# A change to a kernel

A Trainium2 kernel in Tile. Each change is traced through the code before it is run; then its result is given, and at the end why.

## The inputs

From the reference program:

~~~python
D_MODEL = 1024
BATCH = 1
SEQ = 1024
DEPTH = 2
N_MIXERS = 2
N_LAYERS_A = (DEPTH + N_MIXERS - 1) // N_MIXERS
N_LAYERS_B = DEPTH // N_MIXERS
LRU_WIDTH = D_MODEL
LRU_HEADS = 4
LRU_HEAD_DIM = LRU_WIDTH // LRU_HEADS
CONV_WIDTH = 4
LRU_C = 8.0
MIN_RAD = 0.9
MAX_RAD = 0.999
POOL_WINDOWS = (2, 4, 8, 16)
POOL_GROUPS = len(POOL_WINDOWS)
POOL_GROUP_DIM = D_MODEL // POOL_GROUPS
D_FF = 4 * D_MODEL
N_MOD = 6
EPS = 1e-6
kernel_name = "hybrid_rglru_multiscale_pool_adaln"
_drawn_inputs = setup_inputs
def setup_inputs(seed: int = 0) -> dict:
    key = jax.random.key(seed)
    ks = jax.random.split(key, 26)
    f32 = jnp.float32
    nrm = lambda k, shape, s: (jax.random.normal(k, shape, f32) * s)
    d, w, hd, na, nb = D_MODEL, LRU_WIDTH, LRU_HEAD_DIM, N_LAYERS_A, N_LAYERS_B
    rad = jnp.sqrt(jax.random.uniform(ks[15], (na, w), f32, MIN_RAD ** 2, MAX_RAD ** 2))
    return {
        "x": nrm(ks[0], (BATCH, SEQ, d), 1.0),
        "c": nrm(ks[1], (BATCH, d), 1.0),
        "w_mod": nrm(ks[2], (DEPTH, d, N_MOD * d), 0.5 * d ** -0.5),
        "b_mod": nrm(ks[3], (DEPTH, N_MOD * d), 0.02),
        "norm_mix_g": 1.0 + nrm(ks[4], (DEPTH, d), 0.05),
        "norm_ffn_g": 1.0 + nrm(ks[5], (DEPTH, d), 0.05),
        "lru_w_y": nrm(ks[6], (na, d, w), d ** -0.5),
        "lru_b_y": nrm(ks[7], (na, w), 0.02),
        "lru_w_in": nrm(ks[8], (na, d, w), d ** -0.5),
        "lru_b_in": nrm(ks[9], (na, w), 0.02),
        "lru_conv_w": nrm(ks[10], (na, CONV_WIDTH, w), CONV_WIDTH ** -0.5),
        "lru_conv_b": nrm(ks[11], (na, w), 0.02),
        "lru_w_a": nrm(ks[12], (na, LRU_HEADS, hd, hd), hd ** -0.5),
        "lru_b_a": nrm(ks[13], (na, LRU_HEADS, hd), 0.02),
        "lru_w_x": nrm(ks[14], (na, LRU_HEADS, hd, hd), hd ** -0.5),
        "lru_b_x": nrm(ks[16], (na, LRU_HEADS, hd), 0.02),
        "lru_lambda": jnp.log(rad) - jnp.log1p(-rad),
        "lru_w_out": nrm(ks[17], (na, w, d), w ** -0.5),
        "lru_b_out": nrm(ks[18], (na, d), 0.02),
        "pool_w": nrm(ks[19], (nb, POOL_GROUPS, POOL_GROUP_DIM, POOL_GROUP_DIM), POOL_GROUP_DIM ** -0.5),
        "pool_scale": 1.0 + nrm(ks[20], (nb, d), 0.1),
        "ffn_w1": nrm(ks[21], (DEPTH, d, D_FF), d ** -0.5),
        "ffn_w2": nrm(ks[22], (DEPTH, D_FF, d), D_FF ** -0.5),
        "final_norm_g": 1.0 + nrm(ks[23], (d,), 0.05),
    }
def setup_inputs(seed=0):
    import zlib
    import numpy as np
    out = dict(_drawn_inputs(seed))
    spreads = {}
    factors = {'norm_mix_g': 3.223,
     'lru_b_y': 8.0,
     'lru_b_in': 5.359,
     'lru_conv_b': 5.288,
     'lru_b_a': 8.0,
     'lru_b_x': 8.0,
     'lru_b_out': 8.0,
     'norm_ffn_g': 3.31,
     'pool_scale': 3.232}
    for name, (base, spread) in spreads.items():
        noise = np.random.default_rng([zlib.crc32(name.encode()), seed]).standard_normal(out[name].shape)
        drawn = base * np.exp(spread * noise) if base else spread * noise
        out[name] = __import__('jax').numpy.asarray(drawn.astype(out[name].dtype))
    for name, factor in factors.items():
        out[name] = (out[name] * factor).astype(out[name].dtype)
    return out
~~~

## The kernel

This version passes the check below. Parts that the changes do not touch are left out, as marked.

~~~python
# ... lines 1 to 4 stand in the diff
from concourse.masks import make_identity
from concourse._compat import with_exitstack
F32 = mybir.dt.float32
F32R = mybir.dt.float32r
AF = mybir.ActivationFunctionType
ALU = mybir.AluOpType
P = 128
D = 1024
T = 1024
NB = D // P
H = 512
F = 4 * D
NCH = 8
# ... lines 18 to 20 left out
PAD = 15
W = PAD + H
VECS = (
    ["c"]
    + [f"bmod{i}_{j}" for i in range(2) for j in range(6)]
    + [f"gmix{i}" for i in range(2)]
    + [f"gffn{i}" for i in range(2)]
    + ["by", "bin"]
    + [f"cw{k}" for k in range(4)]
    + ["cb", "ba", "bx", "lam", "bout", "pscale", "gfin"]
)
VCOL = {name: i * NB for i, name in enumerate(VECS)}
@with_exitstack
def trunk_kernel(ctx, tc, xT, vecs, wmod, w_k, w_in, w_y, w_g, w_out, w_p, w1, w2, outT):
# ... lines 35 to 48 stand in the diff
        return ps_mm.tile([P, H], F32, tag="mm", name="mm")
    def small_ps():
        return ps_sm.tile([P, H], F32, tag="sm", name="sm")
    vec = const.tile([P, len(VECS) * NB], F32, name="vec")
    nc.sync.dma_start(vec, vecs)
# ... lines 54 to 66 stand in the diff
    mod_raw, k_raw = {}, []
# ... lines 68 to 89 stand in the diff
    ones = const.tile([P, P], F32, name="ones")
    V.memset(ones, 1.0)
    ones_r = const.tile([P, P], F32R, name="ones_r")
    V.tensor_copy(ones_r, ones)
    eps = const.tile([P, 1], F32, name="eps")
    V.memset(eps, EPS)
    cs = const.tile([P, NB], F32, name="cs")
    with tc.issue_after(S.activation(cs, vcol("c"), AF.Sigmoid).ins):
        S.activation(const.tile([P, 1], F32, name="early"), eps, AF.Sqrt)
    V.tensor_mul(cs, cs, vcol("c"))
    cond = const.tile([P, D], F32, name="cond")
    cond_copy = []
    for n in range(2):
        ps = small_ps()
        dg = tmp("dg").rearrange("p (q i) -> p q i", i=P)
        V.tensor_mul(dg, ident[:, None, :].to_broadcast([P, 4, P]),
                     cs[:, 4 * n:4 * n + 4, None].to_broadcast([P, 4, P]))
        PE.matmul(out=ps, lhsT=ones, rhs=dg, start=True, stop=True)
        cond_copy.append(S.copy(cond[:, n * H:(n + 1) * H], ps))
    rate = [0]
# ... lines 110 to 127 stand in the diff
            mm3(ps, unit, k * P, hh[:, k, :], hl[:, k, :], k == 0, k == NB - 1)
        return ps
    mod = {}
    def mod_tile(i, j):
        return const.tile([P, NB], F32, name=f"mod{i}_{j}")
    def mod_column(m, e, raw):
        V.scalar_tensor_tensor(raw, raw, 1.0, cond, op0=ALU.mult, op1=ALU.mult, accum_out=m[:, e:e + 1])
    def mod_bias(i, j, m):
        V.tensor_add(m, m, vcol(f"bmod{i}_{j}"))
        mod[i, j] = m
    def last_traced(engine):
        return next(i for i in reversed(nc.cur_bb.bb.instructions) if i.engine == engine.engine)
    def mod_steps():
# ... lines 141 to 147 stand in the diff
            mod_bias(i, j, m)
    steps = mod_steps()
    def drip(n):
        for _ in range(n):
            next(steps, None)
    def drip_until(i, j):
        while (i, j) not in mod:
            drip(1)
    def norm_scale(g, m, name):
        a = const.tile([P, NB], F32, name=name)
        V.scalar_tensor_tensor(a, m, 1.0, g, op0=ALU.add, op1=ALU.mult)
        return a
    class SumSq:
        def __init__(self, name, n=H, plan="GGGGGGGG"):
            self.name, self.n, self.plan = name, n, plan
            self.parts = {}
            self.i = 0
        def add(self, xb):
# ... lines 166 to 172 stand in the diff
                a = self.parts[who]
                sq = tmp("sq", self.n)
                S.activation(sq, xb, AF.Square)
                return (G if who == "G" else V).tensor_add(a, a, sq)
    def rstd_bcast(ss, trace=None):
        nq = ss.n // P
        parts = list(ss.parts.values())
        ps = small_ps()
        for q in range(nq):
            for pi, a in enumerate(parts):
                PE.matmul(out=ps[:, q:q + 1], lhsT=a[:, q * P:(q + 1) * P], rhs=ones[:, 0:1],
                          start=(pi == 0), stop=(pi == len(parts) - 1))
        r = mp.tile([P, 4], F32, tag="rstd", name="rstd", bufs=2)
        root = S.activation(r[:, 0:nq], ps[:, 0:nq], AF.Sqrt, bias=eps, scale=1.0 / D)
        V.reciprocal(r[:, 0:nq], r[:, 0:nq])
        rh = mp.tile([P, 4], F32R, tag="rstdh", name="rstdh", bufs=2)[:, 0:nq]
        V.tensor_copy(rh, r[:, 0:nq])
        V.tensor_sub(r[:, 0:nq], r[:, 0:nq], rh.bitcast(F32))
        bc = small_ps()[:, 0:ss.n]
        for i, part in enumerate((rh.bitcast(F32), r[:, 0:nq])):
            dg = tmp("dg", ss.n).bitcast(F32R)
            last = V.tensor_mul(dg.rearrange("p (q i) -> p q i", i=P), ident[:, None, :].to_broadcast([P, nq, P]),
                                part[:, :, None].to_broadcast([P, nq, P]))
            PE.matmul(out=bc, lhsT=ones_r, rhs=dg, start=(i == 0), stop=(i == 1))
        if trace is not None:
            trace[S], trace[V] = root, last
        return bc
    def norm_split(x, bc, a, b, hh, hl, lean=()):
        for k in range(NB):
            t = tmp("nt")
            V.scalar_tensor_tensor(t, x[:, k, :], a[:, k:k + 1], bc, op0=ALU.mult, op1=ALU.mult)
            if k in lean:
                S.activation(t, t, AF.Identity, bias=b[:, k:k + 1])
                S.copy(hh[:, k, :], t)
                G.tensor_sub(hl[:, k, :], t, hh[:, k, :].bitcast(F32))
                continue
            last = (S.activation(hh[:, k, :], t, AF.Identity, bias=b[:, k:k + 1]),
                    V.scalar_tensor_tensor(hl[:, k, :], t, b[:, k:k + 1], hh[:, k, :].bitcast(F32),
                                           op0=ALU.add, op1=ALU.subtract))
# ... lines 212 to 219 stand in the diff
            last = s0.add(x[0][:, k, :])
    a, b = const.tile([P, NB], F32, name="amix0"), mod_tile(0, 0)
    b1 = const.tile([P, NB], F32, name="bmix1")
# ... lines 223 to 229 stand in the diff
        if key not in tail_of:
            tail_of[key] = f(*args, **kw)
        else:
            with tc.issue_after(tail_of[key].ins):
                tail_of[key] = f(*args, **kw)
    def column(dst, j, k, scale, first):
        after(V.tensor_tensor_reduce, mod_raw[j, k], mod_raw[j, k], cond, scale, first,
              op0=ALU.mult, op1=ALU.add, accum_out=dst[:, k:k + 1])
    def bias_of(k):
# ... lines 239 to 259 stand in the diff
            after(G.tensor_sub, *args)
    xn = {}
    def normed(k):
        xn[k] = tmp("xn")
        if k == 0:
            after(V.tensor_mul, xn[k], x[0][:, k, :], bc0)
        else:
            after(G.tensor_mul, xn[k], x[0][:, k, :], bc_sb)
    low = prepare(0)
    after(S.copy, bc_sb, bc0)
    bias_of(0)
    for k in range(3):
        normed(k)
# ... lines 273 to 280 stand in the diff
        after(S.activation, hh[0][:, k, :], xn[k], AF.Identity, bias=bk, scale=ak)
        after(S.activation, xn[k], xn[k], AF.Identity, bias=bk, scale=ak)
        if k + 1 < NB:
            scale_of(k + 1)
        after(V.tensor_sub, hl[0][:, k, :], xn[k], hh[0][:, k, :].bitcast(F32))
        if k == 0:
            for args in prepare(0, 1):
                after(V.tensor_sub, *args)
        if k % 2 == 0 and k < 6:
# ... lines 290 to 306 stand in the diff
        xr = tmp("xr", 3 + H)
        if h == 0:
            V.memset(xr[:, 0:3], 0.0)
        else:
            V.tensor_copy(xr[:, 0:3], edge[:, m, :])
        S.activation(xr[:, 3:], ps, AF.Identity, bias=vcol("bin", m))
        if h == 0:
            V.tensor_copy(edge[:, m, :], xr[:, H:H + 3])
        return xr
    def conv(m, xr, h):
        o = xc[h][:, m, :]
        S.activation(o, xr[:, 3:], AF.Identity, bias=vcol("cb", m), scale=vcol("cw3", m))
        for k in (2, 1, 0):
            if (h, m) in ((0, 5), (0, 7), (1, 6), (1, 7)):
                t = tmp("tap")
                S.activation(t, xr[:, k:k + H], AF.Identity, scale=vcol(f"cw{k}", m))
                G.tensor_add(o, o, t)
            else:
                V.scalar_tensor_tensor(o, xr[:, k:k + H], vcol(f"cw{k}", m), o,
                                       op0=ALU.mult, op1=ALU.add)
    s1 = SumSq("m01", plan="VVVVVVVV")
    for k in range(NB):
        s1.add(x[1][:, k, :])
    xr = [conv_input(m, ps6[m], 0) for m in range(6)]
    taken = last_traced(S)
    xr.append(conv_input(6, proj(uin[6], hh[0], hl[0]), 0))
    bc1 = rstd_bcast(s1)
    xr.append(conv_input(7, proj(uin[7], hh[0], hl[0]), 0))
    for m in range(3):
        conv(m, xr[m], 0)
    with tc.issue_after(taken):
        uin.update({m: split_unit(w_in[m], f"in{m}", G) for m in (0, 1)})
    new_h(1)
    last = norm_split(x[1], bc1, a, b, hh[1], hl[1])
    ps2 = [acc_mm() for _ in range(2)]
    for k in range(NB):
        for m in (6, 7):
            mm3(ps2[m - 6], uin[m], k * P, hh[1][:, k, :], hl[1][:, k, :], k == 0, k == NB - 1)
    for e in last:
        behind.enter_context(tc.issue_after(e.ins))
    for m in range(3, NB):
        conv(m, xr[m], 0)
    for m in (6, 7):
        conv(m, conv_input(m, ps2[m - 6], 1), 1)
    for m in range(6):
        if m > 1:
            uin[m] = split_unit(w_in[m], f"in{m}")
        conv(m, conv_input(m, proj(uin[m], hh[1], hl[1]), 1), 1)
    def sm(name):
        return const.tile([P, NB], F32, name=name)
    z = sm("lz")
    S.activation(z, vcol("lam"), AF.Abs)
    S.activation(z, z, AF.Exp, scale=-1.0)
# ... lines 360 to 364 left out
    s2 = sm("ls2")
    V.tensor_mul(s2, s_, s_)
    po = sm("lpo")
    V.tensor_scalar_mul(po, s2, 1.0 / 17.0)
    for n in (15, 13, 11, 9, 7, 5, 3):
        V.scalar_tensor_tensor(po, po, 1.0 / n, s2, op0=ALU.add, op1=ALU.mult)
    V.scalar_tensor_tensor(po, po, 1.0, s_, op0=ALU.add, op1=ALU.mult)
    mn = sm("lmn")
    V.tensor_scalar_min(mn, vcol("lam"), 0.0)
    coef = sm("coef")
    V.scalar_tensor_tensor(coef, po, -2.0, mn, op0=ALU.mult, op1=ALU.add)
    ncoef = sm("ncoef")
    V.tensor_scalar_mul(ncoef, coef, -LRU_C)
# ... lines 378 to 385 stand in the diff
        rs, gs = [], []
        for mi in range(2):
            b = 2 * hd + mi
            for g in range(2):
                ps = acc_mm()
                for k in range(2):
                    mm3(ps, unit, ((g * 2 + k) * 2 + mi) * P, xch[:, k, :], xcl[:, k, :], k == 0, k == 1)
                t = tmp("gate")
                S.activation(t, ps, AF.Sigmoid, bias=vcol("ba" if g == 0 else "bx", b))
                (rs if g == 0 else gs).append(t)
        aa = []
        for mi in range(2):
            b = 2 * hd + mi
            av = tmp("a")
            S.activation(av, rs[mi], AF.Exp, scale=coef[:, b:b + 1])
            S.activation(rs[mi], rs[mi], AF.Tanh, scale=ncoef[:, b:b + 1])
            aa.append(av)
        for mi in range(2):
            e = tmp("asq")
            G.tensor_mul(e, aa[mi], aa[mi])
            V.scalar_tensor_tensor(rs[mi], e, 1.0, rs[mi], op0=ALU.add, op1=ALU.mult)
        for mi in range(2):
            b = 2 * hd + mi
            S.activation(rs[mi], rs[mi], AF.Sqrt)
            hs = xc[h][:, b, :]
            G.tensor_mul(gs[mi], gs[mi], hs)
            V.tensor_mul(gs[mi], gs[mi], rs[mi])
            V.tensor_tensor_scan(hs, aa[mi], gs[mi], 0.0 if h == 0 else carry[:, b:b + 1],
                                 op0=ALU.mult, op1=ALU.add)
            if h == 0:
                V.tensor_copy(carry[:, b:b + 1], hs[:, H - 1:H])
    def gelu_block(m, unit, h):
        ps = proj(unit, hh[h], hl[h])
        g = tmp("gelu")
        S.activation(g, ps, AF.Gelu_apprx_tanh, bias=vcol("by", m))
# ... lines 421 to 427 stand in the diff
    for hd in range(4):
        rate[0] = min(hd, 1)
        ug = split_unit(w_g[hd], f"g{hd}")
        uy = [split_unit(w_y[m], f"y{m}") for m in (2 * hd, 2 * hd + 1)]
        for h in range(2):
            gates(hd, ug, h)
            for mi in range(2):
                gelu_block(2 * hd + mi, uy[mi], h)
            if hd == 3:
                if h == 1:
                    wo = [split_unit(w_out[m], f"o{m}", G) for m in range(4)]
                split_y(h)
    af = [None, None]
    def ffn_norm(i, h, ss):
        if af[i] is None:
            drip_until(i, 3)
            af[i] = norm_scale(vcol(f"gffn{i}"), mod[i, 4], f"affn{i}")
        bc = rstd_bcast(ss)
        new_h(h)
        norm_split(x[h], bc, af[i], mod[i, 3], hh[h], hl[h], (1, 3, 5))
    drip_until(0, 2)
    gtb = const.tile([P, NB], F32, name="gtb")
    V.tensor_mul(gtb, mod[0, 2], vcol("bout"))
    ss = [SumSq("f00", plan="GVGVGVGV"), SumSq("f01", plan="GVGVGVGV")]
    for m0 in (0, 4):
        if m0:
            wo = [split_unit(w_out[m], f"o{m}") for m in range(m0, m0 + 4)]
        for h in range(2):
            for m in range(m0, m0 + 4):
                ps = proj(wo[m - m0], yh[h], yl[h])
                t = tmp("wo")
                S.activation(t, ps, AF.Identity, bias=gtb[:, m:m + 1], scale=mod[0, 2][:, m:m + 1])
                V.tensor_add(x[h][:, m, :], x[h][:, m, :], t)
# ... lines 461 to 499 stand in the diff
                out_ss.add(xb)
    def f2(i, c, halves, out_ss=None, eng=None, side=iter(())):
        for dp in range(4):
            unit = split_unit(w2[i, c, dp], f"w2_{i}_{c}_{dp}", eng)
            for h in halves:
                f2_block(i, c, unit, dp, h, out_ss)
            next(side, None)
    def once(fn):
        fn()
# ... lines 509 to 520 stand in the diff
        for t in range(win - 1):
            G.memset(icnt[:, g, t:t + 1], 1.0 / (t + 1))
    tail = const.tile([P, NB, PAD], F32, name="tail")
# ... lines 524 to 530 stand in the diff
            bias = mod[1, 0] if scale == 1.0 else bmh
            if h == 0:
                V.memset(hx[:, 0:PAD], 0.0)
            else:
                S.copy(hx[:, 0:PAD], tail[:, k, :])
            S.activation(hx[:, PAD:], t, AF.Identity, bias=bias[:, k:k + 1], scale=scale)
            if h == 0:
                S.copy(tail[:, k, :], hx[:, H:H + PAD])
                if scale != 1.0:
                    S.copy(hx[:, PAD - 1:PAD], hx[:, PAD:PAD + 1])
        def sums(hx, win, eng, work=None):
            cur, n = hx, 0
            step = 1
            while step < win:
                if work is None or 2 * step == win:
                    nxt = tmp("pw", W)
                else:
                    nxt = work[:, step.bit_length() % 2, :]
                eng.tensor_add(nxt[:, n + step:W], cur[:, n + step:W], cur[:, n:W - step])
                cur, n = nxt, n + step
                step *= 2
            return cur[:, PAD:W]
        def finish(k, hx, sm_, win):
            d = tmp("pooled")
            V.scalar_tensor_tensor(d, sm_, 1.0 / win, hx[:, PAD:W], op0=ALU.mult, op1=ALU.subtract)
            if h == 0:
                V.tensor_mul(d[:, 0:16], sm_[:, 0:16], icnt[:, k // 2, :])
                V.tensor_sub(d[:, 0:16], d[:, 0:16], hx[:, PAD:PAD + 16])
            split(k, d)
# ... lines 560 to 569 stand in the diff
            if k < 6:
                hxs[k] = tmp("hx", W)
                normed(k, hxs[k], 0.5 if k < 2 else 1.0)
        ahead(0)
        ahead(1)
        yield
        for k in range(6):
            ahead(k + 2)
            hx = hxs[k]
            if k < 2:
                d = tmp("pooled")
                V.tensor_sub(d, hx[:, PAD - 1:W - 1], hx[:, PAD:W])
                split(k, d)
            else:
                win = WINDOWS[k // 2]
                finish(k, hx, sums(hx, win, V), win)
# ... lines 586 to 588 left out
            if k != 0:
                yield
        pooled[h] = hi, lo
    def pool_mix(h, parts, out_ss):
        ph, pl = parts
        up = [split_unit(w_p[q], f"p{q}", G) for q in range(2)]
        for g in (0, 1, 2, 3):
            for mi in range(2):
                m = 2 * g + mi
                ps = acc_mm()
                for k in range(2):
                    mm3(ps, up[g // 2], (((g % 2) * 2 + k) * 2 + mi) * P, ph[:, 2 * g + k, :],
                        pl[:, 2 * g + k, :], k == 0, k == 1)
                xb = x[h][:, m, :]
                V.scalar_tensor_tensor(xb, ps, gp[:, m:m + 1], xb, op0=ALU.mult, op1=ALU.add)
# ... lines 604 to 610 stand in the diff
    V.tensor_scalar_mul(bmh, mod[1, 0], 0.5)
    gp = const.tile([P, NB], F32, name="gp")
    V.tensor_mul(gp, mod[1, 2], vcol("pscale"))
    f2(0, 6, (0,))
    f1(0, 7, (0,))
    f2(0, 7, (0,), sa)
    side = pool_windows(0, sa)
    f2(0, 6, (1,), eng=G, side=side)
    f1(0, 7, (1,), eng=G, side=side)
    for _ in side:
        pass
    pool_mix(0, pooled[0], qa)
    f2(0, 7, (1,), sb, eng=G, side=once(lambda: ffn_norm(1, 0, qa)))
    side = pool_windows(1, sb)
    f1(1, 0, (0,), eng=G, side=side)
    f2(1, 0, (0,), eng=G, side=side)
    for _ in side:
        pass
    pool_mix(1, pooled[1], qb)
    f1(1, 1, (0,), eng=G, side=once(lambda: ffn_norm(1, 1, qb)))
    f1(1, 0, (1,), eng=G)
# ... lines 632 to 641 stand in the diff
        per = H // n
        for k0 in range(0, NB, per):
            o = tmp("o").rearrange("p (k t) -> p k t", k=per)
            for k in range(k0, k0 + per):
                V.scalar_tensor_tensor(o[:, k - k0, :], x[h][:, k, t0:t0 + n], vcol("gfin", k), bc,
                                       op0=ALU.mult, op1=ALU.mult)
            nc.sync.dma_start(osrc[:, k0:k0 + per, h * H + t0:h * H + t0 + n], o)
    def last_chunk(h, t0, n, plan, side=iter(())):
        s = SumSq(f"o{h}{t0}", n, plan)
        for dp in range(4):
            f2_block(1, 7, units[dp], dp, h, s, t0, n)
# ... lines 653 to 668 stand in the diff
    sb = last_chunk(1, 0, n1, "VVVVVVVV", once(lambda: final_norm(rstd_bcast(sa), 0, 0, H)))
    sc = last_chunk(1, n1, H - n1, "VVVVVVVX", mid_norm())
    final_norm(rstd_bcast(sc), 1, n1, H - n1)
def _layout(inputs):
    import numpy as np
    a = {k: np.asarray(v) for k, v in inputs.items()}
    cols = []
    def vec(v):
        cols.append(np.asarray(v).reshape(NB, P).T)
    vec(a["c"])
    for i in range(2):
        for j in range(6):
            vec(a["b_mod"][i, j * D:(j + 1) * D])
# ... lines 682 to 688 left out
        vec(a["lru_conv_w"][0, k])
    for n in ("lru_conv_b", "lru_b_a", "lru_b_x", "lru_lambda", "lru_b_out", "pool_scale", "final_norm_g"):
        vec(a[n])
    def by_block(w):
        k, n = w.shape
        return w.reshape(k // P, P, n // P, P).transpose(2, 1, 0, 3).reshape(n // P, P, k)
    wm = a["w_mod"]
# ... lines 696 to 701 stand in the diff
        "vecs": np.concatenate(cols, axis=1),
        "wmod": wm.reshape(2, D, 6, NB, P).transpose(0, 2, 3, 4, 1),
        "w_k": w_k,
        "w_in": by_block(a["lru_w_in"][0]),
        "w_y": by_block(a["lru_w_y"][0]),
        "w_g": heads.reshape(2, 4, 2, P, 256).transpose(1, 3, 0, 2, 4).reshape(4, P, D),
# ... lines 708 to 714 stand in the diff
    import concourse.bacc as bacc
    from concourse.bass_utils import run_bass_kernel_spmd
    nc = bacc.Bacc("TRN2", target_bir_lowering=False, num_devices=1, dynamic_dma_scratch_size=1024)
    arrays, args = {}, []
    for name, v in _layout(inputs).items():
        v = np.ascontiguousarray(v)
        arrays[f"in_{name}"] = v
        args.append(nc.dram_tensor(f"in_{name}", v.shape, mybir.dt.from_np(v.dtype), kind="ExternalInput").ap())
    out = nc.dram_tensor("outT", (D, T), F32, kind="ExternalOutput").ap()
# ... lines 724 to 726 left out
    return np.ascontiguousarray(np.asarray(r.results[0]["outT"]).T)[None]
~~~

## The check

Each version is built for the chip and then run in the instruction-level simulator with its race detector on. The run must end, and the outputs must be finite and agree with the reference within bounds. A version can fail by a data race, a semaphore race, a deadlock, NaN or inf, wrong values, a read of memory that it has not written, or a refusal by the build. The simulator fills memory that was never written with NaN and refuses most reads of bytes that still belong to an earlier tile. Tile gives a tile its slot at its first write; tiles of one tag take their slots in the order in which the code first writes them, while other ready work may be reordered; a deadlock over slots is found when the kernel is built.

## Change 1, to the kernel above

~~~diff
--- before.py
+++ after.py
@@ -1,4 +1,6 @@
+import itertools
 from contextlib import ExitStack, nullcontext
+from functools import partial
 import concourse.bass as bass
 import concourse.tile as tile
 from concourse import mybir
@@ -35,14 +37,24 @@
     nc = tc.nc
     V, S, G, PE = nc.vector, nc.scalar, nc.gpsimd, nc.tensor
     const = ctx.enter_context(tc.tile_pool(name="const", bufs=1))
-    slots = ctx.enter_context(tc.tile_pool(name="slots", bufs=8))
-    wpool = ctx.enter_context(tc.tile_pool(name="wpool", bufs=4))
-    tp = ctx.enter_context(tc.tile_pool(name="tp", bufs=11))
+    slots = ctx.enter_context(tc.tile_pool(name="slots", bufs=19))
+    rawp = ctx.enter_context(tc.tile_pool(name="rawp", bufs=3))
+    wpool = ctx.enter_context(tc.tile_pool(name="wpool", bufs=8))
+    tp = ctx.enter_context(tc.tile_pool(name="tp", bufs=8))
     mp = ctx.enter_context(tc.tile_pool(name="mp", bufs=1))
     ps_mm = ctx.enter_context(tc.tile_pool(name="ps_mm", bufs=6, space=bass.MemoryType.PSUM))
     ps_sm = ctx.enter_context(tc.tile_pool(name="ps_sm", bufs=2, space=bass.MemoryType.PSUM))
-    def slot(name, dt=F32):
-        return slots.tile([P, NB, H], dt, tag="slot", name=name)
+    def slot(name, shape=(4, H), dt=F32):
+        return slots.tile([P, *shape], dt, tag="slot", name=name)
+    class Blocks:
+        def __init__(self, name, dt=F32):
+            self.tiles = [slot(f"{name}_{i}", dt=dt) for i in range(2)]
+        def __getitem__(self, at):
+            p, k, t = at
+            if isinstance(k, int):
+                return self.tiles[k // 4][p, k % 4, t]
+            assert k.start // 4 == (k.stop - 1) // 4
+            return self.tiles[k.start // 4][p, k.start % 4:(k.stop - 1) % 4 + 1, t]
     def tmp(name, n=H):
         return tp.tile([P, W], F32, tag="t", name=name)[:, 0:n]
     def acc_mm():
@@ -54,13 +66,13 @@
     def vcol(name, b=None):
         c0 = VCOL[name]
         return vec[:, c0:c0 + NB] if b is None else vec[:, c0 + b:c0 + b + 1]
-    x = [slot("xa"), slot("xb")]
+    x = [Blocks("xa"), Blocks("xb")]
     xsrc = xT.rearrange("(b p) t -> p b t", p=P)
     def load_x(h):
         for q in range(4):
             nc.sync.dma_start(x[h][:, 2 * q:2 * q + 2, :], xsrc[:, 2 * q:2 * q + 2, h * H:(h + 1) * H])
     def load(src, name):
-        raw = wpool.tile([P, D], F32, tag="raw", name="raw_" + name)
+        raw = rawp.tile([P, D + 256], F32, tag="raw", name="raw_" + name)[:, 0:D]
         nc.sync.dma_start(raw, src)
         return raw
     load_x(0)
@@ -68,22 +80,21 @@
     def piece(r, q, part):
         n = r.shape[-1] // (2 if q == 0 else 1)
         return part * n, part * n + n
-    mw = [slots.tile([P, 4, D], F32, tag="slot", name=f"mw{q}") for q in range(4)]
+    mw = [slot(f"mw{e}", (2, D)) for e in range(NB)]
     for what in "0w1w23w45w67":
         if what == "w":
             q = len(k_raw)
-            if q % 2 == 0:
-                r2 = mp.tile([P, 2, H], F32, tag="m4", name=f"kr{q}", bufs=2)
-            r1 = wpool.tile([P, D], F32, tag="raw", name=f"raw_k{q}")
-            k_raw.append((r1, r2[:, q % 2, :]))
+            r2 = tmp(f"kr{q}")
+            r1 = rawp.tile([P, D + 256], F32, tag="raw", name=f"raw_k{q}")[:, 0:D]
+            k_raw.append((r1, r2))
             for part in range(2 if q == 0 else 1):
-                for r, c0 in ((r1, 0), (r2[:, q % 2, :], D)):
+                for r, c0 in ((r1, 0), (r2, D)):
                     lo, hi = piece(r, q, part)
                     nc.sync.dma_start(r[:, lo:hi], w_k[q, :, c0 + lo:c0 + hi])
         else:
             e = int(what)
             for j in (1, 0):
-                mod_raw[j, e] = mw[e // 2][:, 2 * (e % 2) + j, :]
+                mod_raw[j, e] = mw[e][:, j, :]
                 nc.sync.dma_start(mod_raw[j, e], wmod[0, j, e])
     ident = const.tile([P, P], F32, name="ident")
     make_identity(nc, ident)
@@ -110,18 +121,21 @@
     def split_unit(src, name, eng=None):
         return split_raw(load(src, name), name, eng)
     def split_raw(raw, name, eng=None):
-        hi = wpool.tile([P, D], F32R, tag="wh", name="wh_" + name)
-        lo = wpool.tile([P, D], F32R, tag="wl", name="wl_" + name)
         drip(rate[0])
-        S.copy(hi, raw)
-        (eng or V).tensor_sub(lo, raw, hi.bitcast(F32))
-        return hi, lo
+        return [split_part(raw[:, c:c + H], f"{name}_{c}", eng) for c in (0, H)]
+    def split_tile(name):
+        return wpool.tile([P, 2, H], F32R, tag="w", name="w_" + name)
+    def split_part(raw, name, eng=None):
+        w, n = split_tile(name), raw.shape[-1]
+        S.copy(w[:, 0, 0:n], raw)
+        (eng or V).tensor_sub(w[:, 1, 0:n], raw, w[:, 0, 0:n].bitcast(F32))
+        return w
     def mm3(ps, unit, col, rh, rl, first, last):
-        hi, lo = unit
-        wh = hi[:, col:col + P]
+        w, c = unit[col // H], col % H
+        wh = w[:, 0, c:c + P]
         PE.matmul(out=ps, lhsT=wh, rhs=rh, start=first, stop=False)
         PE.matmul(out=ps, lhsT=wh, rhs=rl, start=False, stop=False)
-        PE.matmul(out=ps, lhsT=lo[:, col:col + P], rhs=rh, start=False, stop=last)
+        PE.matmul(out=ps, lhsT=w[:, 1, c:c + P], rhs=rh, start=False, stop=last)
     def proj(unit, hh, hl):
         ps = acc_mm()
         for k in range(NB):
@@ -141,7 +155,7 @@
         for i, j in [(0, 2), (0, 4), (0, 3), (0, 5)] + [(1, j) for j in (1, 0, 2, 4, 3, 5)]:
             m = mod_tile(i, j)
             for e in range(NB):
-                raw = wpool.tile([P, D], F32, tag="raw", name=f"mb{i}_{j}_{e}")
+                raw = rawp.tile([P, D + 256], F32, tag="raw", name=f"mb{i}_{j}_{e}")[:, 0:D]
                 nc.sync.dma_start(raw, wmod[i, j, e])
                 mod_column(m, e, raw)
                 yield
@@ -166,7 +180,7 @@
             who = self.plan[self.i]
             self.i += 1
             if who not in self.parts:
-                a = mp.tile([P, H], F32, tag="ssq", name=f"ssq{self.name}{who}", bufs=3)[:, 0:self.n]
+                a = tmp(f"ssq{self.name}{who}", self.n)
                 self.parts[who] = a
                 S.activation(a, xb, AF.Square)
             else:
@@ -212,8 +226,8 @@
         return last
     hh, hl = [None, None], [None, None]
     def new_h(h):
-        hh[h] = slot(f"hh{h}", F32R)
-        hl[h] = slot(f"hl{h}", F32R)
+        hh[h] = Blocks(f"hh{h}", F32R)
+        hl[h] = Blocks(f"hl{h}", F32R)
     s0 = SumSq("m00", plan="VVVVVVVV")
     for k in range(NB):
         with tc.issue_after(cond_copy[k >= 6].ins) if k in (4, 6) else nullcontext():
@@ -223,7 +237,7 @@
     V.scalar_tensor_tensor(b1, vcol("bmod0_1"), 1.0, vcol("gmix0"), op0=ALU.add, op1=ALU.mult)
     new_h(0)
     ps6 = [acc_mm() for _ in range(6)]
-    k2 = slots.tile([P, 4, 2, H], F32R, tag="slot", name="k2")
+    k2 = [slot(f"k2_{i}", (2, 2, H), F32R) for i in range(2)]
     tail_of = {}
     def after(f, *args, **kw):
         key = f.__self__
@@ -239,21 +253,23 @@
         column(b, 0, k, 1.0, vcol("bmod0_0", k))
     def scale_of(k):
         column(a, 1, k, vcol("gmix0", k), b1[:, k:k + 1])
-    bc_sb = mp.tile([P, H], F32, tag="ssq", name="bc_sb", bufs=3)
+    bc_sb = tmp("bc_sb")
     tail_of[V] = last
     scale_of(0)
     bc0 = rstd_bcast(s0, tail_of)
     parts = []
     def prepare(q, part=0):
         if part == 0:
-            parts.append([(wpool.tile([P, D], F32R, tag="wh", name=f"wh_k{q}"),
-                           wpool.tile([P, D], F32R, tag="wl", name=f"wl_k{q}")),
-                          (k2[:, q, 0, :], k2[:, q, 1, :])])
+            parts.append([split_tile(f"k{q}_0"), split_tile(f"k{q}_1"), k2[q // 2][:, q % 2, :, :]])
         low = []
-        for (h_, l_), r_ in zip(parts[q], k_raw[q]):
-            c = slice(*piece(r_, q, part))
-            after(S.copy, h_[:, c], r_[:, c])
-            low.append((l_[:, c], r_[:, c], h_[:, c].bitcast(F32)))
+        def split(w, c, r):
+            after(S.copy, w[:, 0, c], r)
+            low.append((w[:, 1, c], r, w[:, 0, c].bitcast(F32)))
+        r1, r2 = k_raw[q]
+        for i in ((part,) if q == 0 else (0, 1)):
+            split(parts[q][i], slice(0, H), r1[:, i * H:(i + 1) * H])
+        c = slice(*piece(r2, q, part))
+        split(parts[q][2], c, r2[:, c])
         if q == 0:
             return low
         for args in low:
@@ -273,8 +289,8 @@
     for args in low:
         after(V.tensor_sub, *args)
     for k in range(NB):
-        q, c0 = k // 2, (k % 2) * H
-        (hi, lo), (hi2, lo2) = parts[q]
+        q, odd = k // 2, k % 2
+        w1_, w2_ = parts[q][odd], parts[q][2]
         ak, bk = a[:, k:k + 1], b[:, k:k + 1]
         if k > 0:
             bias_of(k)
@@ -290,17 +306,17 @@
             prepare(k // 2 + 1)
         if k + 3 < NB:
             normed(k + 3)
-        for wt, wt2, r in ((hi, hi2, hh), (hi, hi2, hl), (lo, lo2, hh)):
+        for low, r in ((0, hh), (0, hl), (1, hh)):
             for u in range(6):
-                w = wt[:, c0 + u * P:c0 + u * P + P] if u < 4 else wt2[:, c0 // 2 + (u - 4) * P:c0 // 2 + (u - 3) * P]
-                PE.matmul(out=ps6[u], lhsT=w, rhs=r[0][:, k, :],
-                          start=(k == 0 and wt is hi and r is hh), stop=(k == NB - 1 and wt is lo))
+                w, c = (w1_, u * P) if u < 4 else (w2_, odd * 256 + (u - 4) * P)
+                PE.matmul(out=ps6[u], lhsT=w[:, low, c:c + P], rhs=r[0][:, k, :],
+                          start=(k == 0 and low == 0 and r is hh), stop=(k == NB - 1 and low == 1))
     behind = ExitStack()
     for e in (S, V, G):
         behind.enter_context(tc.issue_after(tail_of[e].ins))
     uin = {m: split_unit(w_in[m], f"in{m}") for m in (6, 7)}
     load_x(1)
-    xc = [slot("xca"), slot("xcb")]
+    xc = [Blocks("xca"), Blocks("xcb")]
     edge = const.tile([P, NB, 3], F32, name="edge")
     carry = const.tile([P, NB], F32, name="carry")
     def conv_input(m, ps, h):
@@ -378,8 +394,8 @@
     V.tensor_scalar_mul(coef, coef, LRU_C)
     behind.close()
     def gates(hd, unit, h):
-        xch = mp.tile([P, 2, H], F32R, tag="m4", name="xch", bufs=2)
-        xcl = mp.tile([P, 2, H], F32R, tag="m4", name="xcl", bufs=2)
+        xchl = slot("xchl", (2, 2, H), F32R)
+        xch, xcl = xchl[:, 0, :, :], xchl[:, 1, :, :]
         src = xc[h][:, 2 * hd:2 * hd + 2, :]
         S.copy(xch, src)
         V.tensor_sub(xcl, src, xch.bitcast(F32))
@@ -421,7 +437,7 @@
         V.tensor_mul(xc[h][:, m, :], xc[h][:, m, :], g)
     yh, yl = [None, None], [None, None]
     def split_y(h):
-        yh[h], yl[h] = slot(f"yh{h}", F32R), slot(f"yl{h}", F32R)
+        yh[h], yl[h] = Blocks(f"yh{h}", F32R), Blocks(f"yl{h}", F32R)
         for k in range(NB):
             S.copy(yh[h][:, k, :], xc[h][:, k, :])
             V.tensor_sub(yl[h][:, k, :], xc[h][:, k, :], yh[h][:, k, :].bitcast(F32))
@@ -461,39 +477,133 @@
                 ss[h].add(x[h][:, m, :])
                 if h == 1 and m == 4:
                     ffn_norm(0, 0, ss[0])
-    def f1_block(unit, j, h, u):
+    U = {}
+    SUMS = "t1", "t2", "t3", "t4"
+    def f1_block(unit, j, h, u, fast):
         ps = proj(unit, hh[h], hl[h])
+        jj = j % 2
+        def low(n):
+            return u[n][:, 1, jj, :].bitcast(F32)
+        def put(n, src, eng=V):
+            S.copy(u[n][:, 0, jj, :], src)
+            eng.tensor_sub(u[n][:, 1, jj, :], src, u[n][:, 0, jj, :].bitcast(F32))
         r = tmp("relu")
         S.activation(r, ps, AF.Relu)
-        sq = tmp("usq")
+        if not fast:
+            sq = tmp("usq")
+        else:
+            sq = low({(0, 0): "t2", (1, 0): "t4", (0, 1): "t3"}[j // 2, h]) if (j // 2, h) != (1, 1) else tmp("usq")
         V.scalar_tensor_tensor(sq, ps, 0.0, r, op0=ALU.max, op1=ALU.mult)
-        S.copy(u[:, 0, j, :], sq)
-        V.tensor_sub(u[:, 1, j, :], sq, u[:, 0, j, :].bitcast(F32))
-    U = {}
-    def f1(i, c, halves, by_half=False, eng=None, side=iter(())):
+        if not fast or (j // 2, h) != (0, 1):
+            put((j // 2, h), sq)
+        if fast and (j // 2, h) == (0, 1):
+            V.tensor_sub(low("t2"), sq, low("t2"))
+            put("t1", low("t2"))
+        if fast and (j // 2, h) == (1, 1):
+            t2, t3, t4 = (tmp(n) for n in SUMS[1:])
+            V.tensor_sub(t2, sq, low("t2"))
+            put("t2", t2)
+            V.tensor_sub(t3, sq, low("t3"))
+            put("t3", t3)
+            V.tensor_sub(t4, low("t4"), t2)
+            put("t4", t4)
+    class Ahead:
+        def __init__(self, jobs):
+            self.jobs, self.units = iter(jobs), []
+        def take(self, n=1):
+            self.units += [job() for job in itertools.islice(self.jobs, max(0, n + AHEAD - len(self.units)))]
+            taken, self.units = self.units[:n], self.units[n:]
+            return taken
+    AHEAD = 1
+    def f1_jobs(i, c, eng=None):
+        return [partial(lambda j: split_unit(w1[i, c * 4 + j], f"w1_{i}_{c}_{j}", eng), j) for j in range(4)]
+    def f2_jobs(i, c, eng=None):
+        return [partial(lambda r: f2_weights(i, c, r, eng), r) for r in range(4)]
+    def f1(i, c, halves, by_half=False, eng=None, side=iter(()), fast=False, ahead=None):
+        ahead = ahead or Ahead(f1_jobs(i, c, eng))
+        u = U.setdefault(c, {})
         for h in halves:
-            U[c, h] = slots.tile([P, 2, 4, H], F32R, tag="slot", name=f"u{h}")
-        def get(j):
-            return split_unit(w1[i, c * 4 + j], f"w1_{i}_{c}_{j}", eng)
+            for jp in range(2):
+                if not fast or (jp, h) != (0, 1):
+                    u[jp, h] = slot(f"u{jp}{h}", (2, 2, H), F32R)
+        if fast:
+            u.update({n: slot(f"u{n}", (2, 2, H), F32R) for n in SUMS})
         if by_half:
-            units = [get(j) for j in range(4)]
+            units = ahead.take(4)
             for h in halves:
                 for j in range(4):
-                    f1_block(units[j], j, h, U[c, h])
+                    f1_block(units[j], j, h, u, fast)
                     next(side, None)
         else:
             for j in range(4):
-                unit = get(j)
+                unit, = ahead.take()
                 for h in halves:
-                    f1_block(unit, j, h, U[c, h])
+                    f1_block(unit, j, h, u, fast)
                 next(side, None)
+    def f2_weights(i, c, r, eng=None):
+        raw = rawp.tile([P, D + 256], F32, tag="raw", name=f"raw_w2_{i}_{c}_{r}")
+        nc.sync.dma_start(raw[:, 0:D], w2[i, c, r])
+        drip(rate[0])
+        E = eng or V
+        a11, a12, a22, a21, s3 = (raw[:, n:n + 256] for n in range(0, D + 256, 256))
+        E.tensor_sub(s3, a11, a21)
+        s1 = a21
+        E.tensor_add(s1, a21, a22)
+        wa = split_part(raw[:, 0:H], "a11_a12")
+        s2, s4 = a11, a12
+        E.tensor_sub(s2, s1, a11)
+        E.tensor_sub(s4, a12, s2)
+        wb = split_part(raw[:, H:D], "a22_s1")
+        wc = split_part(raw[:, 0:H], "s2_s4")
+        wd = split_part(s3, "s3")
+        return {1: (wa, 0, (0, 0)), 2: (wa, 256, (1, 0)), 3: (wc, 256, (1, 1)), 4: (wb, 0, "t4"),
+                5: (wb, 256, "t1"), 6: (wc, 0, "t2"), 7: (wd, 0, "t3")}
+    def f2_fast(i, c, ahead):
+        u, g = U[c], mod[i, 5]
+        def product(parts, n):
+            ps = acc_mm()
+            w, c0, ops = parts[n]
+            for k in range(2):
+                mm3(ps, [w], c0 + k * P, u[ops][:, 0, k, :], u[ops][:, 1, k, :], k == 0, k == 1)
+            return ps
+        def add(ps, r, row, h):
+            xb = x[h][:, r + 4 * row, :]
+            V.scalar_tensor_tensor(xb, ps, g[:, r + 4 * row:r + 4 * row + 1], xb, op0=ALU.mult, op1=ALU.add)
+        def scaled(src, r, row):
+            t = tmp("c")
+            S.activation(t, src, AF.Identity, scale=g[:, r + 4 * row:r + 4 * row + 1])
+            return t
+        def add_scaled(t, r, row, h):
+            xb = x[h][:, r + 4 * row, :]
+            G.tensor_add(xb, xb, t)
+        for r in range(4):
+            parts, = ahead.take()
+            m1 = product(parts, 1)
+            c1 = tmp("c1")
+            S.copy(c1, m1)
+            add_scaled(scaled(m1, r, 0), r, 0, 0)
+            add(product(parts, 2), r, 0, 0)
+            m5 = product(parts, 5)
+            add(m5, r, 0, 1)
+            add(m5, r, 1, 1)
+            add(product(parts, 3), r, 0, 1)
+            w = tmp("w16")
+            V.tensor_add(w, product(parts, 6), c1)
+            add_scaled(scaled(w, r, 0), r, 0, 1)
+            V.tensor_add(w, product(parts, 7), w)
+            c7 = scaled(w, r, 1)
+            add_scaled(c7, r, 1, 0)
+            add_scaled(c7, r, 1, 1)
+            add(product(parts, 4), r, 1, 0)
+    W2_COL = (0, 1, 2, 3), (6, 7, 4, 5)
     def f2_block(i, c, unit, dp, h, out_ss=None, t0=0, n=H):
-        u = U[c, h]
+        u = [U[c][jp, h] for jp in range(2)]
         for mi in range(2):
-            m = dp * 2 + mi
+            m = dp + 4 * mi
             ps = acc_mm()[:, 0:n]
             for k in range(4):
-                mm3(ps, unit, k * 256 + mi * P, u[:, 0, k, t0:t0 + n], u[:, 1, k, t0:t0 + n], k == 0, k == 3)
+                rh, rl = (u[k // 2][:, low, k % 2, t0:t0 + n] for low in (0, 1))
+                mm3(ps, unit, W2_COL[mi][k] * P, rh, rl, k == 0, k == 3)
             xb = x[h][:, m, t0:t0 + n]
             V.scalar_tensor_tensor(xb, ps, mod[i, 5][:, m:m + 1], xb, op0=ALU.mult, op1=ALU.add)
             if out_ss is not None:
@@ -509,12 +619,18 @@
         yield
     AB = (0, 1)
     rate[0] = 1
-    f1(0, 0, AB, by_half=True, eng=G, side=once(lambda: ffn_norm(0, 1, ss[1])))
+    def jobs(i, first, last):
+        for c in range(first, last):
+            yield from f1_jobs(i, c, G if (i, c) == (0, 0) else None)
+            yield from f2_jobs(i, c)
+        yield from f1_jobs(i, last)
+    ahead = Ahead(jobs(0, 0, 6))
+    f1(0, 0, AB, by_half=True, side=once(lambda: ffn_norm(0, 1, ss[1])), fast=True, ahead=ahead)
     drip_until(0, 5)
-    f2(0, 0, AB)
+    f2_fast(0, 0, ahead)
     for c in range(1, 6):
-        f1(0, c, AB)
-        f2(0, c, AB)
+        f1(0, c, AB, fast=True, ahead=ahead)
+        f2_fast(0, c, ahead)
     icnt = const.tile([P, 4, 16], F32, name="icnt")
     for g, win in enumerate(WINDOWS):
         G.memset(icnt[:, g, :], 1.0 / win)
@@ -524,7 +640,7 @@
     pooled = {}
     def pool_windows(h, ss):
         bc = rstd_bcast(ss)
-        hi, lo = slot(f"ph{h}", F32R), slot(f"pl{h}", F32R)
+        hi, lo = Blocks(f"ph{h}", F32R), Blocks(f"pl{h}", F32R)
         def normed(k, hx, scale=1.0):
             t = tmp("nt")
             V.scalar_tensor_tensor(t, x[h][:, k, :], am[:, k:k + 1], bc, op0=ALU.mult, op1=ALU.mult)
@@ -560,10 +676,10 @@
         def split(k, d):
             S.copy(hi[:, k, :], d)
             V.tensor_sub(lo[:, k, :], d, hi[:, k, :].bitcast(F32))
-        hx16 = mp.tile([P, 2, W], F32, tag="m4", name="hx", bufs=2)
+        hx16 = slot("hx", (2, W))
         for k in (6, 7):
             normed(k, hx16[:, k - 6, :])
-        work = mp.tile([P, 2, W], F32, tag="m4", name="pwork", bufs=2)
+        work = slot("pwork", (2, W))
         late = [(k, hx16[:, k - 6, :], sums(hx16[:, k - 6, :], 16, G, work), 16) for k in (6, 7)]
         hxs = {}
         def ahead(k):
@@ -604,7 +720,7 @@
                 out_ss.add(xb)
     sa, sb = SumSq("n0a", plan="GVGVGVGV"), SumSq("n0b", plan="VVVVVVVV")
     qa, qb = SumSq("f1a", plan="VVVVVVVV"), SumSq("f1b", plan="VVVVVVVV")
-    f1(0, 6, AB)
+    f1(0, 6, AB, ahead=ahead)
     drip_until(1, 5)
     am = norm_scale(vcol("gmix1"), mod[1, 1], "amix1")
     bmh = const.tile([P, NB], F32, name="bmh")
@@ -632,10 +748,11 @@
     f2(1, 0, (1,))
     f1(1, 1, (1,))
     f2(1, 1, AB)
+    ahead = Ahead(jobs(1, 2, 7))
     for c in range(2, 7):
-        f1(1, c, AB)
-        f2(1, c, AB)
-    f1(1, 7, AB)
+        f1(1, c, AB, fast=True, ahead=ahead)
+        f2_fast(1, c, ahead)
+    f1(1, 7, AB, ahead=ahead)
     osrc = outT.rearrange("(b p) t -> p b t", p=P)
     units = [split_unit(w2[1, 7, dp], f"w2_1_7_{dp}") for dp in range(4)]
     def final_norm(bc, h, t0, n):
@@ -653,16 +770,16 @@
             next(side, None)
         return s
     def mid_norm():
-        o = slot("omid")[:, :, 0:n1]
+        o = Blocks("omid")
         for k in range(NB):
-            G.tensor_scalar_mul(o[:, k, :], x[1][:, k, 0:n1], vcol("gfin", k))
+            G.tensor_scalar_mul(o[:, k, 0:n1], x[1][:, k, 0:n1], vcol("gfin", k))
         yield
-        bc = mp.tile([P, H], F32, tag="ssq", name="bc_mid", bufs=3)[:, 0:n1]
+        bc = tmp("bc_mid", n1)
         S.copy(bc, rstd_bcast(sb))
         for k0 in range(0, NB, 4):
             for k in range(k0, k0 + 4):
-                G.tensor_mul(o[:, k, :], o[:, k, :], bc)
-            nc.sync.dma_start(osrc[:, k0:k0 + 4, H:H + n1], o[:, k0:k0 + 4, :])
+                G.tensor_mul(o[:, k, 0:n1], o[:, k, 0:n1], bc)
+            nc.sync.dma_start(osrc[:, k0:k0 + 4, H:H + n1], o[:, k0:k0 + 4, 0:n1])
         yield
     n1 = 256
     sa = last_chunk(0, 0, H, "GVGVGVGV")
@@ -696,6 +813,8 @@
     w_k = np.concatenate([
         a["lru_w_in"][0][:, c0:c0 + n].reshape(4, 2, P, n).transpose(0, 2, 1, 3).reshape(4, P, 2 * n)
         for c0, n in ((0, H), (H, 256))], axis=2)
+    w2 = a["ffn_w2"].reshape(2, NCH, 4, P, 2, 4, P).transpose(0, 1, 5, 3, 4, 2, 6)
+    w2 = np.concatenate([w2[..., 0, :, :], w2[..., 1, 2:, :], w2[..., 1, :2, :]], axis=4)
     heads = np.stack([a["lru_w_a"][0], a["lru_w_x"][0]])
     return {
         "xT": a["x"][0].T,
@@ -708,7 +827,7 @@
         "w_out": by_block(a["lru_w_out"][0]),
         "w_p": a["pool_w"][0].reshape(2, 2, 2, P, 256).transpose(0, 3, 1, 2, 4).reshape(2, P, D),
         "w1": np.stack([by_block(a["ffn_w1"][i]) for i in range(2)]),
-        "w2": a["ffn_w2"].reshape(2, NCH, 4, P, 4, 256).transpose(0, 1, 4, 3, 2, 5).reshape(2, NCH, 4, P, D),
+        "w2": w2.reshape(2, NCH, 4, P, D),
     }
 def kernel(**inputs):
     import numpy as np
~~~

### Trace

1. Hunks in order.
- Imports: `itertools`, `partial`.
- Pools: `slots` 8×16 KiB → 19×8 KiB; new `rawp` bufs=3; `wpool` bufs=8; `tp` 11 → 8; `Blocks` is two `[P,4,H]` slots.
- `x`, `load`: tag `raw` is now `[P,1280]` fp32.
- `mw`: 8 slots; `kr{q}` moves to tag `t`; `raw_k` moves to `rawp`.
- `split_part`, `mm3`: tag `w`, `[P,2,H]`, two tiles per unit.
- `mod_steps` raw moves to `rawp`; `ssq` to tag `t`; `new_h` uses `Blocks`.
- `k2` two slots; `bc_sb` to `t`; `prepare` and the `ps6` loop re-indexed.
- `xc`, `xchl`, `yh/yl` on `slot`.
- `f1_block(fast)`, `Ahead`, `f2_weights`, `f2_fast`, `W2_COL`: a seven-product scheme.
- Callers; `ph/pl`, `hx`, `pwork`, `omid` on `slot`; `bc_mid` on `t`.
- Host layout of `w2`.

2. Does SBUF hold the new pools? Bytes per partition, tiles rounded to 32 B:
- `slots`: 19 × 8192 = 155648.
- `rawp`: 3 × 5120 = 15360.
- `wpool`: 8 × 4096 = 32768.
- `tp`: W = 527, 2108 → 2112, × 8 = 16896.
- `mp`: `rstd`, `rstdh`, 2 × 2 × 32 = 128.
- Subtotal 220800.

`const`, printed tiles only: `vec` 30 × 8 × 4 = 960; `ident`, `ones`, `ones_r` 1536; `eps`, `cs`, `early` 96; `cond` 4096; eleven `mod` tiles 352; `amix0`, `bmix1` 64; `edge` 96; `carry` 32; `lz`, `ls2`, `lpo`, `lmn`, `coef`, `ncoef` 192; `affn0`, `affn1`, `gtb` 96; `icnt` 256; `tail` 480; `amix1`, `bmh`, `gp` 96. Sum 8352. Lines 360 to 364 are left out and can only add.

Total 220800 + 8352 = 229152.

The Trainium skill, "SBUF — State Buffer", gives 224 KiB = 229376 active bytes per partition, less the DMA-descriptor scratch, which it counts per partition. The kernel sets `dynamic_dma_scratch_size=1024`, leaving 228352.

Cross-check with the passing version: 131072 + 49152 + 23232 + 8448 (`m4`) + 6144 (`ssq`) + 128 + 8352 = 226528, which is 1824 under 228352. The change adds 2624. Without any padding the new total drops by 32 + 64 + 56 to 229000, still above. All pools are entered on `ctx` and live together. The new version is 800 bytes over.

3. Tag `slot`, 19 slots: can a live count exceed it?
- Start: `x[0]` 2, `mw` 8, `hh/hl[0]` 4, `k2` 2, `x[1]` 2 = 18.
- Gates: `x` 4, `xc` 4, `hh/hl` 8, `xchl` 1 = 17. At `split_y(0)`, `hh/hl[0]` are dead and `yh/yl[0]` replace them.
- Fast chunk: `x` 4, `hh/hl` 8, `u` (0,0), (1,0), (1,1), t1..t4 = 7, so 19 exactly. The first write of chunk c+1 needs a release by `f2_fast(c)`, whose matmuls need no further slot.
- Pool phase: 4 + 4 + 2 + 4 + 2 (`hx`, `pwork`) + 2 = 18.
No cycle arises.

4. Tag `t`, 8 slots.
- Start: `kr0..3`, `bc_sb`, `xn0..2` = 8; `xn3` follows once `V.tensor_sub(hl..., xn[0], ...)` has run.
- Conv: `ssq` of `s1` plus `xr0..6` = 8; `dg` takes the `ssq` slot after the column matmuls; `xr7` makes 8; `conv(0..2)` need no `tap` and free three.
- `gates`: 4 `gate`, 2 `a`, 2 `asq` = 8.
- Pool windows: 2 late `pw`, 3 `hx`, 2 working = 7.
Tight, and each peak has a release that needs no new tile.

5. Tags `raw` and `w`. `raw_k3` is the fourth of three slots; it waits on `raw_k0`, freed by `prepare(0,1)` at k=0, which does not need `raw_k3`. `ahead.take(4)` runs 5 jobs: four f1 units fill all 8 `w` slots, and `wa` of `f2_weights(0,0,0)` waits until block (j=0, h=1) frees unit 0. That block needs `ffn_norm(0,1)`, which uses tags `slot` and `t`. The held raw leaves two slots for `drip`. In steady state r and r+1 hold 4 + 4 = 8. These are stalls, not cycles.

6. `prepare` indices. q=0, part 0 writes `parts[0][0]` from `r1[:, 0:512]` and `k2[0][:,0]` columns 0:256; k=0 reads `odd=0`, c up to 384+128 and 128+128. Part 1 writes `parts[0][1]` and columns 256:512 before k=1. At k=7: q=3, `odd=1`, `k2[1][:,1]` columns 256:512, written by `prepare(3)` at k=4. `low` is reused as a loop index only after `for args in low` has run. Every read has its writer.

7. Host layout. After the transpose the axes are (i, c, r, p, row, k, col); the concatenation gives row0 k0..3, row1 k2,3, row1 k0,1, that is `a11, a12, a22, a21`. `W2_COL[1] = (6,7,4,5)` puts k=0 at block 6 and k=2 at block 4, and `m = dp + 4*mi` equals row×4 + r. The plain path matches.

8. Moving sums, per `jj`. Block (0,0) leaves b11 in `low("t2")`; (0,1) leaves b12 in `low("t3")`, turns `low("t2")` into T1 = b12 − b11 and puts t1; (1,0) leaves b21 in `low("t4")`. Block (1,1) forms t2 = b22 − T1, t3 = b22 − b12, t4 = b21 − t2 = −T4, each into a `tmp` before `put` overwrites the low half. Both loop orders reach (0,0) before (0,1) and all three before (1,1).

9. Products. s3 = a11 − a21 is taken before `a21` becomes s1; `wa` is split before `a11`, `a12` become s2, s4; these are accesses to one tile that Tile orders. `wd` is written and read on 0:256 only.
- C11 = M1 + M2.
- C12 = M5 + M3 + (M6 + M1).
- C21 = c7 + a22·(−T4).
- C22 = c7 + M5.
These are the Winograd identities, scaled by `g` of the output row. `G.tensor_add` and `G.tensor_sub` see SBUF only, as the Trainium skill, "PSUM — Partial Sum Buffer", requires; `V.tensor_add(w, product, c1)` has one PSUM input; each product opens its own bank with `start` at k=0. `m1` is read by ScalarE alone, `m5` by VectorE alone. On fp32 writes through `low(n)` into a float32r tile the Trainium skill does not say; the last writer before each matmul is the float32r `tensor_sub` in `put`.

10. Tail. `o[:, 0:4, 0:256]` and `o[:, 4:8, 0:256]` each stay in one tile and are written by the `gfin` loop first; final `units` take 8 `w` slots.

11. Weighing. Steps 3 to 10 find no cycle, unwritten read or wrong formula. Step 2 finds 229152 bytes asked against 228352 available, on every schedule and before anything runs; it rests on the scratch being 1024 bytes per partition. Were the scratch not deducted, 224 bytes would remain and the full counts of steps 3 to 5 would be the next risk. The forecast is a refusal by the build for lack of SBUF space.

Verdict before the run: the build refuses it (chance of passing: 14 in 100).

### Result

The version was refused by the build.

~~~text
ValueError: Not enough space for pool "tp" with 16.5 kb per partition, max_allocated=0 in MemoryType.SB. There was 15.625 kb per partition left
  Pool allocated at kernel.py:43
  line 844, in kernel: trunk_kernel(tc, *args, out)
~~~

## Trying a fix

Step 2 found this: the new pools ask for more SBUF than is left. The message gives the split: `tp` wants 8 × 2112 = 16896 bytes, 16.5 kb, and 15.625 kb is 16000 bytes, so it is 896 bytes short; `mp` needs 128 more. A repair must free 1024 bytes. The 256-column tail of `raw` alone costs 3072.

~~~diff
--- before.py
+++ after.py
@@ -73,5 +73,5 @@
             nc.sync.dma_start(x[h][:, 2 * q:2 * q + 2, :], xsrc[:, 2 * q:2 * q + 2, h * H:(h + 1) * H])
     def load(src, name):
-        raw = rawp.tile([P, D + 256], F32, tag="raw", name="raw_" + name)[:, 0:D]
+        raw = rawp.tile([P, D], F32, tag="raw", name="raw_" + name)
         nc.sync.dma_start(raw, src)
         return raw
@@ -86,5 +86,5 @@
             q = len(k_raw)
             r2 = tmp(f"kr{q}")
-            r1 = rawp.tile([P, D + 256], F32, tag="raw", name=f"raw_k{q}")[:, 0:D]
+            r1 = rawp.tile([P, D], F32, tag="raw", name=f"raw_k{q}")
             k_raw.append((r1, r2))
             for part in range(2 if q == 0 else 1):
@@ -156,5 +156,5 @@
             m = mod_tile(i, j)
             for e in range(NB):
-                raw = rawp.tile([P, D + 256], F32, tag="raw", name=f"mb{i}_{j}_{e}")[:, 0:D]
+                raw = rawp.tile([P, D], F32, tag="raw", name=f"mb{i}_{j}_{e}")
                 nc.sync.dma_start(raw, wmod[i, j, e])
                 mod_column(m, e, raw)
@@ -542,19 +542,19 @@
                 next(side, None)
     def f2_weights(i, c, r, eng=None):
-        raw = rawp.tile([P, D + 256], F32, tag="raw", name=f"raw_w2_{i}_{c}_{r}")
-        nc.sync.dma_start(raw[:, 0:D], w2[i, c, r])
+        raw = rawp.tile([P, D], F32, tag="raw", name=f"raw_w2_{i}_{c}_{r}")
+        nc.sync.dma_start(raw, w2[i, c, r])
         drip(rate[0])
         E = eng or V
-        a11, a12, a22, a21, s3 = (raw[:, n:n + 256] for n in range(0, D + 256, 256))
+        a11, a12, a22, a21 = (raw[:, n:n + 256] for n in range(0, D, 256))
+        wa = split_part(raw[:, 0:H], "a11_a12")
+        s3, s1 = a11, a21
         E.tensor_sub(s3, a11, a21)
-        s1 = a21
         E.tensor_add(s1, a21, a22)
-        wa = split_part(raw[:, 0:H], "a11_a12")
+        wb = split_part(raw[:, H:D], "a22_s1")
+        wd = split_part(s3, "s3")
         s2, s4 = a11, a12
-        E.tensor_sub(s2, s1, a11)
+        E.tensor_sub(s2, a22, s3)
         E.tensor_sub(s4, a12, s2)
-        wb = split_part(raw[:, H:D], "a22_s1")
         wc = split_part(raw[:, 0:H], "s2_s4")
-        wd = split_part(s3, "s3")
         return {1: (wa, 0, (0, 0)), 2: (wa, 256, (1, 0)), 3: (wc, 256, (1, 1)), 4: (wb, 0, "t4"),
                 5: (wb, 256, "t1"), 6: (wc, 0, "t2"), 7: (wd, 0, "t3")}
~~~

Three `raw` slots of 4096 bytes free 3072 against 1024 missing, so 2048 remain. `s3` may overwrite `a11` once `wa` is split, and s2 = a22 − s3 equals s1 − a11, so the seven products keep their operands. The split tiles stay four per `r`. The hidden risk is a slot deadlock: `slots` peaks at 19, `tp` at 8, and `raw_k3` waits for `raw_k0` while later tiles queue. Passing is somewhat likelier than not. Chance of passing: 63 in 100.

The patched version was refused by the build.

~~~text
DOES NOT COMPILE: [INTERNAL_ERROR] [NCC_INLA001] Unhandled exception with message: === BIR verification failed ===
Reason: Instruction output is consumed by FP32r matmult I-3262 but is not rounded to FP32r
Instruction: I-2889
Opcode: TensorScalarPtr
Instruction Source: (TensorScalarPtr: I-2889)Source Kernel "kernel:"File "kernel.py",line 496
Output index: 0
Argument AP:
Access Pattern: [[2048,128],[1,512]]
Offset: 1024
Memory Location: {ut2_2794}@SB<0,132448>(128x8192)#Internal DebugInfo: <ut2_2794||[128, 2, 2, 512]>
[cut]
~~~

### A second try, on top of the first

The space fault is gone: allocation now passes, and the refusal is a second fault that the first one hid. The message, cut at its end, names an output at offset 1024 of `ut2`, an FP32 write that an FP32r matmul consumes unrounded. Offset 1024 is the low half, `jj` 0, of `[2, 2, H]`. Block (0, 0) of the change writes `sq` there through `low("t2")`, a `bitcast(F32)`; the rounded write of `put("t2", t2)` comes only later and does not satisfy the verifier. `low("t3")` and `low("t4")` park values likewise, and the subtraction into `low("t2")` repeats the write. A repair must keep fp32 results out of matmul tiles. Rounding the parked values would lose bits, and separate parking tiles lack space. The split pairs (0, 0), `t1` and (1, 0) already hold high and low parts of b11, T1 and b21, and b22 − b12 equals t2 − b11.

~~~diff
--- before.py
+++ after.py
@@ -483,6 +483,9 @@
         ps = proj(unit, hh[h], hl[h])
         jj = j % 2
-        def low(n):
-            return u[n][:, 1, jj, :].bitcast(F32)
+        def half(n, low):
+            return u[n][:, low, jj, :].bitcast(F32)
+        def less(dst, src, n):
+            V.tensor_sub(dst, src, half(n, 0))
+            V.tensor_sub(dst, dst, half(n, 1))
         def put(n, src, eng=V):
             S.copy(u[n][:, 0, jj, :], src)
@@ -490,21 +493,19 @@
         r = tmp("relu")
         S.activation(r, ps, AF.Relu)
-        if not fast:
-            sq = tmp("usq")
-        else:
-            sq = low({(0, 0): "t2", (1, 0): "t4", (0, 1): "t3"}[j // 2, h]) if (j // 2, h) != (1, 1) else tmp("usq")
+        sq = tmp("usq")
         V.scalar_tensor_tensor(sq, ps, 0.0, r, op0=ALU.max, op1=ALU.mult)
         if not fast or (j // 2, h) != (0, 1):
             put((j // 2, h), sq)
         if fast and (j // 2, h) == (0, 1):
-            V.tensor_sub(low("t2"), sq, low("t2"))
-            put("t1", low("t2"))
+            less(sq, sq, (0, 0))
+            put("t1", sq)
         if fast and (j // 2, h) == (1, 1):
             t2, t3, t4 = (tmp(n) for n in SUMS[1:])
-            V.tensor_sub(t2, sq, low("t2"))
+            less(t2, sq, "t1")
             put("t2", t2)
-            V.tensor_sub(t3, sq, low("t3"))
+            less(t3, t2, (0, 0))
             put("t3", t3)
-            V.tensor_sub(t4, low("t4"), t2)
+            V.tensor_sub(t4, half((1, 0), 0), t2)
+            V.tensor_add(t4, t4, half((1, 0), 1))
             put("t4", t4)
     class Ahead:
~~~

Every writer of the `u` tiles is now a float32r output in `put`, so the verifier's complaint has no line left among them. Both loop orders write (0, 0), `t1` and (1, 0) before block (1, 1) reads them. The slot total is unchanged, and `t2` to `t4` are first written later; tag `t` needs five tiles at once there beside the held sums. The remaining risks are the low parts' rounding, which is small, a changed slot order, and faults not yet reached in simulation. Chance of passing: 80 in 100.

The patched version passed the check.

The patched version passed, so both refusals are cured for the check; it was not run on a chip. The first patch alone got past allocation and was then refused; the second was tested only on top of it. The seven products, pools and slot counts stay. Given up are the 256-column tail of `raw`, the low halves as parking space and `s1` as the source of `s2`. The second forecast's "tag `t` needs five tiles at once there" is false: in the code's order `relu` ends with `sq`, `sq` with `t2`, and `t3` before `t4`, so that block needs two.

## Why change 1 failed

All pools are entered on `ctx` and live together, so `tp` must fit in what `const`, `slots`, `rawp` and `wpool` leave: that rule comes from the first message. The Trainium skill, "SBUF — State Buffer", gives 224 KiB active per partition less the DMA scratch; with `dynamic_dma_scratch_size=1024` that is likely 228352. Before the change `tp` had 11 slots, yet the pools together took 2624 bytes less.

The second message gives another rule: an arithmetic result that an FP32r matmul consumes must be written as float32r. Read with the code, it also shows that an earlier fp32 write to the same bytes of the tile is refused even when a rounded write replaces it before the matmul. Before the change `f1_block` kept `sq` in `tmp("usq")` and wrote `u` through float32r outputs only, so no such write existed.

On a chip. The build refuses this version, so no program exists and nothing reaches a chip.

The trace in hindsight. Step 2 decided the first refusal, by the right cause, and its pool sums recount correctly. Its figure "800 bytes over" is low: the shortage was 896 at `tp`, 1024 with `mp`. The printed code does not show where the missing 224 bytes lie; the left-out lines 360 to 364, which the step flagged, likely hold part of them.

Step 4, "2 `asq` = 8", overcounts: each `asq` is consumed within its own loop trip, so `gates` needs 7. The patched version keeps the counts of 19, 3, 8 and 8 slots and passed, so the slots of steps 3 to 5 suffice there, with `t2` to `t4` first written later.

Step 9 came upon the second fault, the fp32 writes through `low(n)`, and let it go because the last writer before each matmul is float32r. The build did not accept that ground, and step 11 found nothing wrong in steps 3 to 10.

To carry over. When a change resizes pools that all live together in a kernel already near the SBUF limit, add bufs × padded largest tile per tag in bytes, `const` included. Compare the total with 224 KiB less the scratch the kernel sets, before tracing any dataflow. Then check that every arithmetic write to a tile that an FP32r matmul reads, not just the last, has a float32r output.
